# A change to a kernel

A Trainium2 kernel in raw Bass. Each change is traced through the code before it is run; then its result is given, and at the end why.

## The inputs

From the reference program:

~~~python
D_MODEL = 1024
BATCH = 1
SEQ = 512
DEPTH = 2
N_MIXERS = 3
N_A = len(range(0, DEPTH, N_MIXERS))
N_B = len(range(1, DEPTH, N_MIXERS))
N_C = len(range(2, DEPTH, N_MIXERS))
N_SUBLAYERS = 3
N_MOD = 3
CONV_WIDTH = 31
N_HEADS = 16
HEAD_DIM = D_MODEL // N_HEADS
Q_BLOCK = 128
POOL_WINDOWS = (2, 4, 8, 16)
POOL_GROUPS = len(POOL_WINDOWS)
POOL_GROUP_DIM = D_MODEL // POOL_GROUPS
D_FF = ((8 * D_MODEL // 3 + 127) // 128) * 128
EPS = 1e-6
kernel_name = "hybrid_conv_stickbreak_pool_macaron"
_drawn_inputs = setup_inputs
def setup_inputs(seed: int = 0) -> dict:
    key = jax.random.key(seed)
    ks = jax.random.split(key, 26)
    n = lambda k, shape, s: jax.random.normal(k, shape, jnp.float32) * s
    D, F, G = D_MODEL, D_FF, POOL_GROUP_DIM
    return {
        "x": n(ks[0], (BATCH, SEQ, D), 1.0),
        "c": n(ks[1], (BATCH, D), 1.0),
        "cond_w": n(ks[2], (D, D), D ** -0.5),
        "cond_b": n(ks[3], (D,), 0.02),
        "ada_w": n(ks[4], (DEPTH, D, N_SUBLAYERS * N_MOD * D), 0.1 * D ** -0.5),
        "ada_b": n(ks[5], (DEPTH, N_SUBLAYERS * N_MOD * D), 0.02),
        "norm_g": 1.0 + n(ks[6], (DEPTH, N_SUBLAYERS, D), 0.02),
        "ffn_w1": n(ks[7], (DEPTH, 2, D, F), D ** -0.5),
        "ffn_w3": n(ks[8], (DEPTH, 2, D, F), D ** -0.5),
        "ffn_w2": n(ks[9], (DEPTH, 2, F, D), F ** -0.5),
        "a_w_in": n(ks[10], (N_A, D, 2 * D), D ** -0.5),
        "a_b_in": n(ks[11], (N_A, 2 * D), 0.02),
        "a_dw": n(ks[12], (N_A, CONV_WIDTH, D), CONV_WIDTH ** -0.5),
        "a_dw_b": n(ks[13], (N_A, D), 0.02),
        "a_ln_g": 1.0 + n(ks[14], (N_A, D), 0.02),
        "a_ln_b": n(ks[15], (N_A, D), 0.02),
        "a_w_out": n(ks[16], (N_A, D, D), D ** -0.5),
        "a_b_out": n(ks[17], (N_A, D), 0.02),
        "b_w_qkv": n(ks[18], (N_B, D, 3 * D), D ** -0.5),
        "b_q_g": 1.0 + n(ks[19], (N_B, HEAD_DIM), 0.02),
        "b_k_g": 1.0 + n(ks[20], (N_B, HEAD_DIM), 0.02),
        "b_w_o": n(ks[21], (N_B, D, D), D ** -0.5),
        "p_w": n(ks[22], (N_C, POOL_GROUPS, G, G), G ** -0.5),
        "p_b": n(ks[23], (N_C, POOL_GROUPS, G), 0.02),
        "p_scale": 1.0 + n(ks[24], (N_C, D), 0.1),
    }
def setup_inputs(seed=0):
    import zlib
    import numpy as np
    out = dict(_drawn_inputs(seed))
    spreads = {}
    factors = {'cond_b': 8.0,
     'a_b_in': 4.394,
     'a_ln_g': 4.194,
     'a_ln_b': 4.71,
     'a_b_out': 2.816,
     'b_q_g': 8.0,
     'b_k_g': 22.63}
    for name, (base, spread) in spreads.items():
        noise = np.random.default_rng([zlib.crc32(name.encode()), seed]).standard_normal(out[name].shape)
        drawn = base * np.exp(spread * noise) if base else spread * noise
        out[name] = __import__('jax').numpy.asarray(drawn.astype(out[name].dtype))
    for name, factor in factors.items():
        out[name] = (out[name] * factor).astype(out[name].dtype)
    return out
~~~

## The kernel

This version passes the check below. Parts that the changes do not touch are left out, as marked.

~~~python
from contextlib import ExitStack
import numpy as np
import concourse.bass as bass
from concourse import mybir
F32 = mybir.dt.float32
F32R = mybir.dt.float32r
U32 = mybir.dt.uint32
ALU = mybir.AluOpType
ACT = mybir.ActivationFunctionType
P = 128
S = 512
D = 1024
F = 2816
KD = D // P
# ... lines 15 to 17 left out
PB = [5] * KD
TV = [W - 4 * b for b in PB]
# ... lines 20 to 29 left out
SLAB = KD * 2 * P
DOWN = HF * P
GW = 512
# ... lines 33 to 35 left out
N_UP = [0, 50, 88, 142]
N_DOWN = [n + KF for n in N_UP]
N_CONV = N_DOWN[0] + 2 * KD
N_OUT = N_CONV + KD
N_QKV = N_DOWN[2] + 2 * KD
N_WO = N_QKV + 12
assert N_UP[1] == N_OUT + 4 and N_UP[2] == N_DOWN[1] + 2 * KD and N_UP[3] == N_WO + 4
VEC = {}
_at = 0
for _name, _n in (("norm_g", 6 * KD), ("ada_b", 2 * 9 * KD), ("cond_b", KD), ("c", KD), ("b_in", 2 * KD),
                  ("dw_b", KD), ("ln_g", KD), ("ln_b", KD), ("b_out", KD), ("qk_g", 2)):
# ... lines 47 to 61 stand in the diff
        def sb(name, shape, dt=F32):
            return ctx.enter_context(nc.sbuf_tensor(name, shape, dt))
        def sem(name):
            return ctx.enter_context(nc.semaphore(name))
        x = sb("x", [P, KD, S])
        with nc.sbuf_tensor("stk0", [P, 6, S], F32R) as stk0:
            pass
        act_tmp = sb("act_tmp", [P, 2, S])
        with nc.sbuf_tensor("sq_tmp", [P, 2, S], F32) as sq_tmp:
            pass
        parts = sb("parts", [P, 2, S], F32R)
        ss = sb("ss", [P, S])
        ada_acc = sb("ada_acc", [P, GW])
        fac_hi, fac_lo = parts[:, 0, :], parts[:, 1, :]
        ident = sb("ident", [P, P])
        ones = sb("ones", [P, P])
# ... lines 78 to 81 left out
        e_pre = sb("e_pre", [P, KD])
        e_col = sb("e_col", [P, KD])
# ... lines 84 to 90 left out
        raw0 = sb("raw0", [P, SLAB])
        w0 = sb("w0", [P, 2, SLAB], F32R)
        raw = [raw0, None]
        wsp = [w0, None]
        with ExitStack() as scope:
            def ov(name, shape, dt=F32):
                return scope.enter_context(nc.sbuf_tensor(name, shape, dt))
            raw[1] = ov("raw1", [P, SLAB])
            wsp[1] = ov("w1", [P, 2, SLAB], F32R)
            ada_raw = ov("ada_raw", [P, 4, GW])
            g_hi = ov("g_hi", [P, KF, S], F32R)
            g_lo = ov("g_lo", [P, KF, S], F32R)
        with ExitStack() as scope:
            ov("pad_h", [P, 4 * SLAB + 2 * KF * S])
            h_hi = ov("h_hi", [P, KD, S], F32R)
# ... lines 106 to 112 stand in the diff
            u = ov("u", [P, 2, S + W - 1])
            v_odd = ov("v_odd", [P, S])
# ... lines 115 to 150 left out
        ps = ctx.enter_context(nc.psum_tensor("ps", [P, 8, S], F32))
        pair = [[ps[:, 0, :], ps[:, 1, :]], [ps[:, 2, :], ps[:, 3, :]]]
        down_ps = [ps[:, 4, :], ps[:, 5, :]]
        row = ps[:, 6, :]
        ada_ps = ps[:, 7, 0:8]
        ada_rows = ps[:, 7, 0:P].rearrange("p (n r) -> p n r", n=4)
        ada_t = ps[:, 7, P:2 * P]
        mean_row = ps[:, 7, :]
        pivot_row = ps[:, 6, :]
        ln_sq, ln_sum = ps[:, 4, 0:4], ps[:, 0, 0:4]
        pivot_ps = ps[:, 7, 0:4]
        pivot_col, off_sq = st[:, 24:28], st[:, 28:32]
# ... lines 163 to 169 stand in the diff
        con_s = sem("con_in")
        out_s = sem("out_written")
        ones_done = sem("ones_done")
        hi_done = sem("hi_done")
        lo_done = sem("lo_done")
# ... lines 175 to 181 stand in the diff
        e_done = sem("e_done")
        sq_done = sem("sq_done")
        ss_step = sem("ss_step")
# ... lines 185 to 194 left out
        gs_done = sem("gs_done")
# ... lines 196 to 204 left out
        shift_step = sem("shift_step")
        bias_sum = sem("bias_sum")
        bias_done = sem("bias_done")
        fac_kept = sem("fac_kept")
        u0_done = sem("u0_done")
        h_done = sem("h_done")
        h_odd_done = sem("h_odd_done")
# ... lines 212 to 260 left out
        def vcol(name, i, n=1):
            return vec[:, VEC[name] + i:VEC[name] + i + n]
        def mod(layer, sub, which, i=0, n=KD):
            at = ((layer * 3 + sub) * 3 + which) * KD + i
            return mods[:, at:at + n]
# ... lines 266 to 272 left out
        def restack(queue, c, groups):
# ... lines 274 to 277 left out
            for g in groups:
                for j in range(4):
                    at = TV[c] + PB[c] * j
                    queue.dma_start(u_blk[32 * j:32 * j + 32, c % 2, g, 0:n],
                                    u[32 * g:32 * g + 32, c % 2, at:at + n]).then_inc(ublk_s[c % 2], 16)
# ... lines 283 to 287 left out
            return 6 * m
        def entry(m):
# ... lines 290 to 295 stand in the diff
            return (sq_tmp if c % 4 >= 2 else act_tmp)[:, c % 2, :]
        @block.sync
        def _(sp):
            def load(n, src, cols=SLAB):
                if n >= 2:
                    sp.wait_ge(lo_done, n - 1)
                sp.dma_start(raw[n % 2][:, 0:cols], src).then_inc(raw_s[n % 2], 16)
# ... lines 303 to 311 left out
            def ffn_loads(j):
                nb = Q_BODIES[j]
# ... lines 314 to 323 left out
                for lo_i, hi_i in ((1, 7), (7, KD)) if j == 0 else ((1, KD),):
                    with sp.Fori(lo_i, hi_i) as i:
                        for s in range(2):
                            sp.wait_ge(lo_done, N_DOWN[j] + 2 * i - 1 + s)
                            sp.dma_start(raw[s][:, 0:DOWN], down_in[2 * KD * j + 2 * i + s, :, :]) \
                                .then_inc(raw_s[s], 16)
                        if hi_i == 7:
# ... lines 331 to 349 stand in the diff
            sp.wait_ge(x_done, KD)
            sp.dma_start(dw[:, :, :], dw_in).then_inc(dw_s, 16)
            sp.dma_start(dw_blk[:, :], dwb_in).then_inc(dw_s, 16)
            for c in range(KD):
                load(N_CONV + c + 2, mix_in[c + 2, :, :])
                restack(sp, c, (0, 1))
# ... lines 356 to 372 left out
            for c in range(KD):
                at, s_in = stk[c % 2], stk_s[c % 2]
# ... lines 375 to 399 left out
        def _(pool):
            pool.memset(eps_col, EPS).then_inc(ones_done, 1)
            pool.memset(ones[:, :], 1.0).then_inc(ones_done, 1)
            def squares(m, c):
                if c == 0 or c == KD - 1:
                    return
                pool.wait_ge(sq_done, KD * m + c + 1)
                if c > 1:
                    pool.wait_ge(ss_step, ss_steps(m) + c - 1)
                a = sq_tmp[:, 0, :] if c == 1 else ss[:, :]
                pool.tensor_tensor(ss[:, :], a, sq_tmp[:, c % 2, :], ALU.add).then_inc(ss_step, 1)
            def h_odds(m):
                for c in range(1, KD, 2):
# ... lines 413 to 420 stand in the diff
            h_odds(1)
            def v_add(c):
# ... lines 423 to 470 left out
        def _(act):
            def hi(n, cols=SLAB):
                act.wait_ge(raw_s[n % 2], 16 * (n // 2 + 1))
                if n >= 2:
                    act.wait_ge(slab_done, n - 1)
                act.activation(wsp[n % 2][:, 0, 0:cols], raw[n % 2][:, 0:cols], ACT.Copy).then_inc(hi_done, 1)
# ... lines 477 to 484 left out
            def root(m):
# ... lines 486 to 490 left out
                act.activation(st[:, 4:8], row[:, 0:4], ACT.Sqrt, bias=eps_col, scale=1.0 / D) \
                    .then_inc(sqrt_done, 1)
            def entry_high(m, c):
                if c == 0:
                    act.wait_ge(gs_done, (m if m < 2 else m - 1) + 1)
                act.activation(entry(m)[0][:, c, :], x[:, c, :], ACT.Copy, scale=gs[:, c:c + 1]).then_inc(ehi_done, 1)
# ... lines 497 to 503 stand in the diff
                            act.wait_ge(slab_done, FIRST[m] + 1)
                    shift = mod(layer, sub, 0, c, 1)
                    if c % 2:
                        act.activation(t_buf(c), t_buf(c), ACT.Identity, bias=shift).then_inc(hsum_done, 1)
                        act.wait_ge(hsum_done, h_odd_parts(m) + c // 2 + 1)
                        act.activation(h_hi[:, c, :], t_buf(c), ACT.Copy).then_inc(hhi_done, 1)
                    else:
                        act.activation(h_hi[:, c, :], t_buf(c), ACT.Identity, bias=shift).then_inc(hhi_done, 1)
# ... lines 512 to 521 stand in the diff
                    act.activation(tmp, pair[s][0], ACT.Silu).then_inc(silu_done, 1)
                act.wait_ge(g_full, KF * j + 2 * i + s + 1)
                act.activation(g_hi[:, 2 * i + s, :], tmp, ACT.Copy).then_inc(ghi_done, 1)
                if split:
                    act.wait_ge(raw_s[s], 16 * (N_UP[j] // 2 + 2) + 16 * i)
                    act.activation(wsp[s][:, 0, :], raw[s][:, :], ACT.Copy).then_inc(hi_done, 1)
            def ffn(j, m, nxt, last=False):
                nb = Q_BODIES[j]
# ... lines 530 to 539 left out
                for d in range(KD):
# ... lines 541 to 543 left out
                    elif not last:
                        hi(nxt)
                    if not last:
                        square(m, d, x[:, d, :], x_done, KD * max(0, m - 2) + d + 1)
                        entry_high(m, d)
                if not last:
                    hi(nxt + 1)
# ... lines 551 to 562 stand in the diff
            root(1)
            h_his(1, 0, 1)
            def distance(c):
                act.wait_ge(cen_done, c + 1)
# ... lines 567 to 574 stand in the diff
                    act.activation(act_tmp[:, c % 2, :], pair[c % 2][1], ACT.Sigmoid, bias=vcol("b_in", KD + c)) \
                        .then_inc(sig_done, 1)
                if c < KD - 1:
                    hi(N_CONV + c + 2)
# ... lines 579 to 680 left out
        def _(dve):
            def lo(n, cols=SLAB):
# ... lines 683 to 713 stand in the diff
            def factor(m):
                vv, sd, y0, y1 = st[:, 0:4], st[:, 4:8], st[:, 8:12], st[:, 16:20]
                if m == 2:
                    dve.wait_ge(stat_done, m + 1)
                    dve.wait_ge(off_step, 3)
                    dve.scalar_tensor_tensor(out=vv, in0=ln_sq, scalar=1.0 / D, in1=off_sq, op0=ALU.mult,
                                             op1=ALU.subtract).then_inc(vec_step, 1)
                    centre(2)
                    dve.wait_ge(sqrt_done, m + 1)
                else:
                    dve.wait_ge(sqrt_done, m + 1)
                    dve.tensor_scalar(vv, row[:, 0:4], 1.0 / D, EPS, ALU.mult, ALU.add).then_inc(vec_step, 1)
                dve.reciprocal(y0, sd).then_inc(vec_step, 1)
                dve.wait_ge(vec_step, 4 * m + 2)
                dve.tensor_tensor(y1, y0, y0, ALU.mult).then_inc(vec_step, 1)
                dve.wait_ge(vec_step, 4 * m + 3)
                dve.scalar_tensor_tensor(out=y1, in0=y1, scalar=-0.5, in1=vv, op0=ALU.mult, op1=ALU.mult) \
                    .then_inc(vec_step, 1)
                dve.wait_ge(vec_step, 4 * m + 4)
                dve.scalar_tensor_tensor(out=sd, in0=y1, scalar=1.5, in1=y0, op0=ALU.add, op1=ALU.mult) \
                    .then_inc(fac_step, 1)
                dve.wait_ge(fac_step, m + 1)
                dve.tensor_copy(st_r[:, :], sd).then_inc(facr_step, 1)
                for part in range(2):
                    if part == 1:
                        dve.tensor_tensor(y0, sd, f32(st_r[:, :]), ALU.subtract).then_inc(facr_step, 1)
                    dve.wait_ge(facr_step, 2 * m + part + 1)
                    dve.tensor_tensor(
                        (fac_hi, fac_lo)[part].rearrange("p (c m) -> p c m", c=4),
                        ident[:, :].rearrange("p (c m) -> p c m", c=1).broadcast_to((P, 4, P)),
# ... lines 744 to 750 stand in the diff
            def entry_low(m, c):
                dve.wait_ge(ehi_done, KD * ENTRY[m] + c + 1)
                e = entry(m)
                dve.scalar_tensor_tensor(out=e[1][:, c, :], in0=x[:, c, :], scalar=gs[:, c:c + 1],
                                         in1=f32(e[0][:, c, :]), op0=ALU.mult, op1=ALU.subtract).then_inc(elo_done, 1)
            def shift_sums(m):
                n = FIRST[m]
                dve.wait_ge(raw_s[0], 16 * (n // 2 + 1))
                for k in range(KD):
                    src, w = raw[0][:, 2 * k * P:2 * (k + 1) * P], mod(*MODS[m], 0, k, 1)
                    if k == 0:
                        dve.tensor_scalar(shift_acc, src, w, None, ALU.mult).then_inc(shift_step, 1)
                    else:
                        dve.wait_ge(shift_step, KD * ENTRY[m] + k)
                        dve.scalar_tensor_tensor(out=shift_acc, in0=src, scalar=w, in1=shift_acc, op0=ALU.mult,
                                                 op1=ALU.add).then_inc(shift_step, 1)
            def keep_bias(m):
                dve.wait_ge(bias_sum, ENTRY[m] + 1)
                if m == 1:
                    for b in range(2):
                        dve.tensor_tensor(b0[:, b:b + 1], bias_ps[:, b:b + 1], vcol("b_in", KD * b), ALU.add) \
                            .then_inc(bias_done, 1)
                    dve.drain().then_inc(bias_done, 1)
                else:
                    dve.tensor_copy(b0[:, :], bias_ps).then_inc(bias_done, 1)
            def first_factor(m, dst, src):
                if src is pair[0][0] or src is pair[0][1]:
                    dve.wait_ge(slab_done, FIRST[m] + 1)
# ... lines 779 to 793 stand in the diff
                        elif b >= 4:
                            dve.wait_ge(h_done, h_parts(m) + b // 2 - 1)
                        dve.scalar_tensor_tensor(out=t_buf(b), in0=x[:, b, :], scalar=gs[:, b:b + 1],
                                                 in1=row, op0=ALU.mult, op1=ALU.mult).then_inc(t_done, 1)
                    dve.wait_ge(hhi_done, KD * m + c + 1)
# ... lines 799 to 806 stand in the diff
                dve.wait_ge(gate_done, k)
            def x_add(d, src):
                dve.scalar_tensor_tensor(out=x[:, d, :], in0=src, scalar=gt[:, d:d + 1], in1=x[:, d, :],
                                         op0=ALU.mult, op1=ALU.add).then_inc(x_done, 1)
            def up_step(j, i, s, ada, split=True, take=True, first=None):
# ... lines 812 to 818 stand in the diff
                    dve.wait_ge(silu_done, f + 1)
                    dve.wait_ge(u0_done, 2 * ENTRY[first] + 2)
                    dve.scalar_tensor_tensor(out=tmp, in0=up_tmp[1], scalar=b0[:, 1:2], in1=tmp, op0=ALU.add,
                                             op1=ALU.mult).then_inc(g_full, 1)
                else:
                    dve.wait_ge(silu_done, f + 1)
                    dve.tensor_tensor(tmp, tmp, pair[s][1], ALU.mult).then_inc(g_full, 1)
                dve.wait_ge(ghi_done, f + 1)
                dve.tensor_tensor(g_lo[:, 2 * i + s, :], tmp, f32(g_hi[:, 2 * i + s, :]),
                                  ALU.subtract).then_inc(g_done, 1)
                if split:
                    dve.wait_ge(hi_done, n + 3)
                    dve.tensor_tensor(wsp[s][:, 1, :], raw[s][:, :], f32(wsp[s][:, 0, :]), ALU.subtract) \
                        .then_inc(lo_done, 1)
                else:
                    lo(N_DOWN[j] + s, DOWN)
                if ada:
                    q = Q_FFN[j] + i
                    if s == 0 and take:
                        ada_take(q - 1)
                    dve.wait_ge(ada_s, 16 * (2 * q - 11 + s))
# ... lines 840 to 851 stand in the diff
                            up_step(j, i, s, True)
                if nb < 10:
                    with dve.Fori(max(nb, 1), 10) as i:
                        for s in range(2):
                            up_step(j, i, s, False)
# ... lines 857 to 863 left out
                for d in range(KD):
# ... lines 865 to 876 left out
                    if j == 0 and 1 <= d <= 6:
# ... lines 878 to 881 left out
                        ada_half(q, s, ada_raw, ada_acc[:, :])
                if nb == 11:
                    ada_take(Q_FFN[j] + 10 if j else Q_DOWN + 2)
                if m:
                    entry_low(m, KD - 1)
# ... lines 887 to 908 stand in the diff
                b = slice(32 * j, 32 * j + 32)
                dve.tensor_copy(eye_blk[b, :], ident[b, b]).then_inc(eye_done, 1)
# ... lines 911 to 918 left out
            def taps(c, lo_t, hi_t):
                for t in range(lo_t, hi_t):
                    src = u[:, c % 2, t:t + S]
                    w = dw[:, c, t:t + 1]
                    dst = v[:, c, :] if t % 2 == 0 else v_odd[:, :]
# ... lines 924 to 936 left out
            def from_pivot(c):
                dve.wait_ge(pivot_done, 1)
                dve.wait_ge(v_done, c + 1)
                dve.scalar_tensor_tensor(out=prod[:, c, :], in0=pivot_row, scalar=-1.0 / (PIVOT * P), in1=v[:, c, :],
                                         op0=ALU.mult, op1=ALU.add).then_inc(cen_done, 1)
            first_factor(1, prod[:, 0, :], pair[0][1]).then_inc(u0_done, 1)
            first_factor(1, prod[:, 1, :], pair[0][0]).then_inc(u0_done, 1)
            for c in range(KD):
                dve.wait_ge(sig_done, c + 1)
                if c >= 2:
                    dve.wait_ge(ublk_s[c % 2], 256 * (c // 2))
# ... lines 948 to 954 stand in the diff
                dve.wait_ge(u_done, c + 1)
                taps(c, 0, 1)
                if c < KD - 1:
                    lo(N_CONV + c + 2)
# ... lines 959 to 1137 left out
        def _(pe):
# ... lines 1139 to 1142 left out
            def two_chunks(slot, banks, m=None, between=None, at_k=2):
                w = wsp[slot]
                for k in range(KD):
                    if k == at_k and between:
                        between()
                    at = [slice((2 * k + b) * P, (2 * k + b + 1) * P) for b in range(2)]
# ... lines 1149 to 1162 left out
                    for b in range(2):
                        last = pe.matmul(banks[b], w[:, 0, at[b]], h_lo[:, k, :], start=False, stop=(k == KD - 1),
                                         skip_group_check=True)
                return last
            def first_slab(m):
                hi_, lo_ = entry(m)
                w = wsp[0]
                if m in (3, 6):
                    pe.wait_ge(x_done, KD * (m - 2) + KD - 2)
# ... lines 1172 to 1180 stand in the diff
                        at = slice((2 * k + b) * P, (2 * k + b + 1) * P)
                        last = triple(pair[0][b], w[:, 0, at], w[:, 1, at], hi_[:, k, :], lo_[:, k, :],
                                      k == 0, k == KD - 1)
                    if k < KD - 1:
                        last.then_inc(e_used, 1)
                return last
            def bias_sums(m):
                pe.wait_ge(shift_step, KD * (ENTRY[m] + 1))
                if m in (1, 4):
                    pe.wait_ge(mod_done, (Q_DOWN + 2 if m == 1 else Q_FFN[1] + 10) + 1)
                for b in range(2):
                    last = pe.matmul(bias_ps[:, b:b + 1], shift_acc[:, b * P:(b + 1) * P], ones[:, 0:1], start=True,
                                     stop=True, skip_group_check=True)
                last.then_inc(bias_sum, 1)
            def two_chunks_in_turn(slot, banks):
                w = wsp[slot]
                for b in range(2):
                    for k in range(KD):
                        at = slice((2 * k + b) * P, (2 * k + b + 1) * P)
# ... lines 1200 to 1205 left out
            def sums(m):
                def add(src, first, sem_):
                    for c in range(4):
                        last = pe.matmul(row[:, c:c + 1], src[:, c * P:(c + 1) * P], ones[:, 0:1],
                                         start=(first and c == 0), stop=not first, skip_group_check=True)
                    if sem_ is not None:
                        last.then_inc(sem_, 1)
                pe.wait_ge(ss_step, ss_steps(m) + 6)
                add(ss, True, None)
                pe.wait_ge(sq_done, KD * m + KD)
                add(sq_tmp[:, 1, :], False, stat_done)
            def spread(m):
                pe.wait_ge(rdiag_done, 2 * m + 1)
                pe.matmul(row, ones_r[:, :], fac_hi, start=True, stop=False)
                pe.wait_ge(rdiag_done, 2 * m + 2)
                pe.matmul(row, ones_r[:, :], fac_lo, start=False, stop=True).then_inc(row_done, 1)
            def ada_reduce(q):
                pe.wait_ge(ada_step, 8 * q + (STEP0 - 40))
                for b in range(4):
                    last = pe.matmul(ada_rows[32 * b:32 * b + 32, :, :], ones[:, 0:32],
# ... lines 1226 to 1250 stand in the diff
                reduce_ = (lambda: ada_reduce(Q_FFN[j] + i - 1)) if ada and s == 1 else None
# ... lines 1252 to 1263 stand in the diff
                            up_step(j, i, s, None, True)
                if nb < 11:
                    with pe.Fori(nb + 1, 11) as i:
                        for s in range(2):
                            up_step(j, i, s, None, False)
                with pe.Fori(0, KD // 2) as i:
                    for s in range(2):
                        for half in range(2):
# ... lines 1272 to 1274 left out
                            for k in range(HF):
                                at = slice(k * P, (k + 1) * P)
# ... lines 1277 to 1279 left out
                            last.then_inc(slab_done, 1)
                    if j == 0:
                        ada_reduce(Q_DOWN - 1 + i)
                if j and nb == 11:
# ... lines 1284 to 1294 stand in the diff
                if c >= 2:
                    pe.wait_ge(u_done, c - 1)
                if c == 0:
                    first_slab(1).then_inc(slab_done, 1)
                    return
                two_chunks(c % 2, pair[c % 2], 1 if c == 1 else None, pivot if c == PIVOT + 1 else None, 4) \
                    .then_inc(slab_done, 1)
# ... lines 1302 to 1310 left out
            def conv_taps(c):
# ... lines 1312 to 1315 left out
                for t in range(PB[c]):
                    for g in range(4):
                        at = (g * PB[c] + t) * 32
                        last = pe.matmul(ps[32 * g:32 * g + 32, 4 + c % 2, :], taps_w[:, c % 2, at:at + 32],
                                         u_blk[:, c % 2, g, t:t + S], start=(t == 0), stop=(t == PB[c] - 1),
                                         skip_group_check=True)
# ... lines 1322 to 1363 left out
            for s in range(12):
# ... lines 1365 to 1370 left out
                else:
# ... lines 1372 to 1374 left out
                    for c in range(4):
                        dst = pair[s % 2][c // 2][:, 256 * (c % 2):256 * (c % 2) + 256]
                        for k in range(KD):
                            at = slice(2 * P * k, 2 * P * (k + 1))
# ... lines 1379 to 1390 left out
            def logits(t, p):
# ... lines 1392 to 1394 left out
                at = stk[c2 % 2]
# ... lines 1396 to 1406 left out
                for c in blocks:
                    keys = slice(P * c, P * (c + 1))
                    seen = slice(P * c, S)
                    for part in range(2):
                        last = pe.matmul(zps[:, span(base, c, P * c)], at[:, half, keys],
                                         at[:, 2 + 2 * half + part, seen], start=False, stop=False,
                                         skip_group_check=True)
# ... lines 1414 to 1518 left out
~~~

## The check

Each version is built for the chip and then run in the instruction-level simulator with its race detector on. The run must end, and the outputs must be finite and agree with the reference within bounds. A version can fail by a data race, a semaphore race, a deadlock, NaN or inf, wrong values, a read of memory that it has not written, or a refusal by the build. The simulator fills memory that was never written with NaN and refuses most reads of bytes that still belong to an earlier tile.

## Change 1, to the kernel above

~~~diff
--- before.py
+++ after.py
@@ -47,15 +47,17 @@
     VEC[_name] = _at
     _at += _n
 NVEC = _at
-START_ROWS = [6, 6, 6, 7, 7, 7]
-STEP0 = sum(START_ROWS)
+START = [0, 1, 4, 5, 2, 3]
+START_AT = [(0, 1), (2, 3), (4, 5), (6, 7), (8, 9), (0, 1)]
+START_USE = [1, 1, 1, 1, 1, 2]
+STEP0 = 1
 Q_FFN = [6, 20, 31]
 Q_BODIES = [11, 11, 7, 0]
 Q_DOWN = 17
-ENTRY = {1: 0, 3: 1, 4: 2, 5: 3, 6: 4}
-FIRST = {1: N_CONV, 3: N_UP[1], 4: N_UP[2], 5: N_QKV, 6: N_UP[3]}
-FFN_ENTRY = [None, 3, 4, 6]
-MODS = {1: (0, 1), 3: (0, 2), 4: (1, 0), 5: (1, 1), 6: (1, 2)}
+ENTRY = {0: 0, 1: 1, 3: 2, 4: 3, 5: 4, 6: 5}
+FIRST = {0: N_UP[0], 1: N_CONV, 3: N_UP[1], 4: N_UP[2], 5: N_QKV, 6: N_UP[3]}
+FFN_ENTRY = [0, 3, 4, 6]
+MODS = {0: (0, 0), 1: (0, 1), 3: (0, 2), 4: (1, 0), 5: (1, 1), 6: (1, 2)}
 def trunk(nc, x_in, up_in, down_in, mix_in, ada_in, vec_in, dw_in, dwb_in, con_in, ind_in, sel_in, out):
     ctx = ExitStack()
     with ctx:
@@ -106,7 +108,7 @@
             h_lo = ov("h_lo", [P, KD, S], F32R)
         with ExitStack() as scope:
             ov("pad_a", [P, 4 * SLAB])
-            stage = [ov(f"stage{i}", [P, 4, GW]) for i in range(6)]
+            stage = [ov(f"stage{i}", [P, 4, GW]) for i in range(10)]
         with ExitStack() as scope:
             ov("pad_b", [P, 4 * SLAB])
             v = ov("v", [P, KD, S])
@@ -163,7 +165,7 @@
         zps = ps[:, :, :].rearrange("p b s -> p (b s)")
         x_in_s = [sem(f"x_in{i}") for i in range(2)]
         vec_s = sem("vec_in")
-        stage_s = [sem(f"stage_in{i}") for i in range(6)]
+        stage_s = [sem(f"stage_in{i}") for i in range(10)]
         raw_s = [sem("raw0_in"), sem("raw1_in")]
         ada_s = sem("ada_in")
         dw_s = sem("dw_in")
@@ -175,7 +177,6 @@
         slab_done = sem("slab_done")
         half_done = sem("half_done")
         ada_step = sem("ada_step")
-        start_pe = sem("start_pe")
         ada_col = sem("ada_col")
         ada_sum = sem("ada_sum")
         mod_done = sem("mod_done")
@@ -290,6 +291,11 @@
             return (e_hi, e_lo) if m in (3, 6) else (h_hi, h_lo)
         shift_acc = act_tmp[:, 1, 0:2 * P]
         bias_ps = ps[:, 7, 16:18]
+        c_wide, e_wide = (ada_acc[:, 32 * KD * i:32 * KD * (i + 1)].rearrange("p (k r) -> p k r", r=32) for i in range(2))
+        def wide(ap):
+            return ap.rearrange("p (k r) -> p k r", r=1).broadcast_to((P, KD, 32))
+        def bias_steps(m):
+            return ENTRY[m] + 1 + (2 if m else 0)
         def qk_square(c):
             return (sq_tmp if c % 4 >= 2 else sq_qk)[:, c % 2, :]
         def t_buf(c):
@@ -331,19 +337,22 @@
                             load_ada(2 * Q_DOWN - 1 + i)
             sp.dma_start(vec[:, :], vec_in).then_inc(vec_s, 16)
             sp.dma_start(ident[:, :], con_in[:, 0, :]).then_inc(vec_s, 16)
-            for a in range(12):
-                g = a // 2 - 3
-                if a >= 6:
-                    sp.wait_ge(ada_step, sum(START_ROWS[:g]) + (START_ROWS[g] if a % 2 else 4))
-                if a >= 6 and a % 2:
-                    sp.wait_ge(start_pe, g + 1)
-                sp.dma_start(stage[a % 6][:, :, :].rearrange("p k n -> p (k n)"), ada_in[a, :, :]) \
-                    .then_inc(stage_s[a % 6], 16)
-                if a == 5:
-                    for i in range(2):
-                        sp.dma_start(x[:, 4 * i:4 * i + 4, :], x_in[:, 4 * i:4 * i + 4, :]).then_inc(x_in_s[i], 16)
-            for s in range(2):
-                load(N_UP[0] + s, up_in[s, :, :])
+            def load_group(n):
+                for s in range(2):
+                    b, a = START_AT[n][s], 2 * START[n] + s
+                    if START_USE[n] == 2:
+                        sp.wait_ge(ada_sum, 1)
+                    sp.dma_start(stage[b][:, :, :].rearrange("p k n -> p (k n)"), ada_in[a, :, :]).then_inc(stage_s[b], 16)
+            load_group(0)
+            load_group(1)
+            for i in range(2):
+                sp.dma_start(x[:, 4 * i:4 * i + 4, :], x_in[:, 4 * i:4 * i + 4, :]).then_inc(x_in_s[i], 16)
+            load(N_UP[0], up_in[0, :, :])
+            load_group(2)
+            load_group(3)
+            load(N_UP[0] + 1, up_in[1, :, :])
+            load_group(4)
+            load_group(5)
             ffn_loads(0)
             for c in range(2):
                 load(N_CONV + c, mix_in[c, :, :])
@@ -413,8 +422,6 @@
                     pool.wait_ge(hhi_done, KD * m + c + 1)
                     pool.tensor_tensor(h_lo[:, c, :], t_buf(c), f32(h_hi[:, c, :]), ALU.subtract) \
                         .then_inc(h_odd_done, 1)
-            for c in range(KD):
-                squares(0, c)
             h_odds(0)
             for c in range(KD):
                 squares(1, c)
@@ -497,7 +504,7 @@
             def h_his(m, layer, sub):
                 for c in range(KD):
                     act.wait_ge(t_done, KD * m + c + 1)
-                    if m and entry(m)[0] is h_hi:
+                    if entry(m)[0] is h_hi:
                         if c < KD - 1:
                             act.wait_ge(e_used, (KD - 1) * ENTRY[m] + c + 1)
                         else:
@@ -512,10 +519,10 @@
             def up_step(j, i, s, split=True, first=None):
                 n = N_UP[j] + 2 * i + s
                 tmp = act_tmp[:, s, :]
-                if first:
+                if first is not None:
                     tmp = up_tmp[0]
                     act.wait_ge(u0_done, 2 * ENTRY[first] + 1)
-                    act.wait_ge(bias_done, ENTRY[first] + 1)
+                    act.wait_ge(bias_done, bias_steps(first))
                     act.activation(tmp, tmp, ACT.Silu, bias=b0[:, 0:1]).then_inc(silu_done, 1)
                 else:
                     act.wait_ge(slab_done, n + 1)
@@ -551,12 +558,15 @@
             act.wait_ge(ones_done, 2)
             act.activation(st[:, 21:22], ones[:, 0:1], ACT.Silu)
             act.wait_ge(mod_done, 2)
+            act.activation(e_wide, wide(e_pre[:, :]), ACT.Silu).then_inc(e_done, 1)
             act.activation(e_col[:, :], e_pre[:, :], ACT.Silu).then_inc(e_done, 1)
             for c in range(KD):
                 square(0, c, x[:, c, :], x_in_s[c // 4], 16)
+            hi(N_UP[0])
             table()
+            for c in range(KD):
+                entry_high(0, c)
             root(0)
-            hi(N_UP[0])
             hi(N_UP[0] + 1)
             h_his(0, 0, 0)
             ffn(0, 1, N_CONV)
@@ -567,8 +577,8 @@
                 act.activation(prod[:, c, :], prod[:, c, :], ACT.Square).then_inc(sq_done, 1)
             for c in range(KD):
                 if c == 0:
-                    act.wait_ge(u0_done, 1)
-                    act.wait_ge(bias_done, 3)
+                    act.wait_ge(u0_done, 2 * ENTRY[1] + 1)
+                    act.wait_ge(bias_done, bias_steps(1))
                     act.activation(prod[:, 0, :], prod[:, 0, :], ACT.Sigmoid, bias=b0[:, 1:2]).then_inc(sig_done, 1)
                 else:
                     act.wait_ge(slab_done, N_CONV + c + 1)
@@ -683,31 +693,29 @@
                 dve.wait_ge(hi_done, n + 1)
                 dve.tensor_tensor(wsp[n % 2][:, 1, 0:cols], raw[n % 2][:, 0:cols], f32(wsp[n % 2][:, 0, 0:cols]), ALU.subtract) \
                     .then_inc(lo_done, 1)
-            def ada_half(q, s, buf, acc, rows=4):
-                for k in range(rows):
-                    a = (sum(START_ROWS[:q]) if isinstance(q, int) and q < 6 else 8 * q + (STEP0 - 48)) + 4 * s + k
-                    col = 4 * s + k
-                    w = e_col[:, col:col + 1] if not isinstance(q, int) or q >= 2 else vcol("c", col)
+            def ada_half(q, s, buf, acc):
+                for k in range(4):
+                    a = 8 * q + (STEP0 - 48) + 4 * s + k
+                    w = e_col[:, 4 * s + k:4 * s + k + 1]
                     if s == 0 and k == 0:
                         dve.tensor_scalar(acc, buf[:, k, :], w, None, ALU.mult).then_inc(ada_step, 1)
                     else:
                         dve.wait_ge(ada_step, a)
                         dve.scalar_tensor_tensor(out=acc, in0=buf[:, k, :], scalar=w, in1=acc, op0=ALU.mult,
                                                  op1=ALU.add).then_inc(ada_step, 1)
-            def ada_take(q):
-                dve.wait_ge(ada_sum, q + 1)
+            def ada_take(q, n=None):
+                n = q if n is None else n
+                dve.wait_ge(ada_sum, n + 1)
                 if isinstance(q, int) and q < 2:
                     dst, b = e_pre[:, 4 * q:4 * q + 4], vcol("cond_b", 4 * q, 4)
                 else:
                     dst = mods[:, :].rearrange("p (g n) -> p g n", n=4)[:, q - 2, :]
                     b = vcol("ada_b", 0, 144).rearrange("p (g n) -> p g n", n=4)[:, q - 2, :]
-                if not isinstance(q, int) or q >= 6:
-                    dve.transpose(ada_t, ps[:, 7, 0:P]).then_inc(ada_col, 1)
-                    dve.wait_ge(ada_col, q - 5)
-                    dve.tensor_tensor(dst, ada_t.rearrange("p (n r) -> p n r", n=4)[:, :, 0], b, ALU.add) \
-                        .then_inc(mod_done, 1)
-                    return
-                dve.tensor_tensor(dst, ada_ps.rearrange("p (n b) -> p n b", b=2)[:, :, 0], b, ALU.add).then_inc(mod_done, 1)
+                dve.transpose(ada_t, ps[:, 7, 0:P]).then_inc(ada_col, 1)
+                dve.wait_ge(ada_col, n + 1)
+                dve.tensor_tensor(dst, ada_t.rearrange("p (n r) -> p n r", n=4)[:, :, 0], b, ALU.add).then_inc(mod_done, 1)
+            def start_take(n):
+                ada_take(START[n], n)
             def centre(c):
                 dve.scalar_tensor_tensor(out=v[:, c, :], in0=mean_row, scalar=-1.0 / D, in1=v[:, c, :], op0=ALU.mult,
                                          op1=ALU.add).then_inc(vc_done, 1)
@@ -744,7 +752,7 @@
                         (f32(st_r[:, :]), y0)[part].rearrange("p (c m) -> p c m", m=1).broadcast_to((P, 4, P)),
                         ALU.mult).then_inc(rdiag_done, 1)
             def gains(m, layer, sub):
-                dve.wait_ge(mod_done, 2 + 18 * layer + 6 * sub + 4)
+                dve.wait_ge(mod_done, 2 + 18 * layer + 6 * sub + 4 if m else 4)
                 dve.scalar_tensor_tensor(out=gs[:, :], in0=mod(layer, sub, 1), scalar=1.0,
                                          in1=vcol("norm_g", (3 * layer + sub) * KD, KD), op0=ALU.add,
                                          op1=ALU.mult).then_inc(gs_done, 1)
@@ -779,15 +787,20 @@
                 dve.wait_ge(fac_kept, ENTRY[m] + 1)
                 return dve.tensor_tensor(dst, src, ss[:, :], ALU.mult)
             def h_lows(m, layer, sub):
+                factor(m)
+                if m == 0:
+                    start_take(4)
+                lo(FIRST[m] + 1)
                 if m:
-                    factor(m)
-                    lo(FIRST[m] + 1)
                     keep_bias(m)
-                else:
-                    gains(m, layer, sub)
                 dve.wait_ge(gs_done, (m if m < 2 else m - 1) + 1)
                 dve.wait_ge(row_done, m + 1)
                 for c in range(0, KD, 2):
+                    if m == 0 and c == 0:
+                        dve.wait_ge(mod_done, 5)
+                    if m == 0 and c == 4:
+                        start_take(5)
+                        dve.wait_ge(mod_done, 6)
                     for b in (c, c + 1):
                         if b >= 4 and b % 2:
                             dve.wait_ge(h_odd_done, h_odd_parts(m) + b // 2 - 1)
@@ -799,8 +812,11 @@
                     dve.scalar_tensor_tensor(out=h_lo[:, c, :], in0=t_buf(c), scalar=mod(layer, sub, 0, c, 1),
                                              in1=f32(h_hi[:, c, :]), op0=ALU.add, op1=ALU.subtract) \
                         .then_inc(h_done, 1)
-                if m:
-                    dve.tensor_copy(ss[:, :], row).then_inc(fac_kept, 1)
+                dve.tensor_copy(ss[:, :], row).then_inc(fac_kept, 1)
+                if m == 0:
+                    dve.wait_ge(h_odd_done, 3)
+                    shift_sums(0)
+                    keep_bias(0)
             def gate(layer, sub, k, factor_):
                 dve.wait_ge(mod_done, 2 + 18 * layer + 6 * sub + 6)
                 dve.tensor_scalar(gt[:, :], mod(layer, sub, 2), 1.0, factor_, ALU.add, ALU.mult).then_inc(gate_done, 1)
@@ -812,7 +828,7 @@
                 n = N_UP[j] + 2 * i + s
                 f = KF * j + 2 * i + s
                 tmp = act_tmp[:, s, :]
-                if first:
+                if first is not None:
                     tmp = up_tmp[0]
                     first_factor(first, up_tmp[0], pair[0][0]).then_inc(u0_done, 1)
                     first_factor(first, up_tmp[1], pair[0][1]).then_inc(u0_done, 1)
@@ -840,12 +856,8 @@
                     ada_half(q, s, ada_raw, ada_acc[:, :])
             def ffn(j, k, layer, sub, nxt, last=False, m=None):
                 nb = Q_BODIES[j]
-                if nb:
-                    for s in range(2):
-                        up_step(j, 0, s, True, take=False, first=FFN_ENTRY[j] if s == 0 else None)
-                elif FFN_ENTRY[j]:
-                    for s in range(2):
-                        up_step(j, 0, s, False, first=FFN_ENTRY[j] if s == 0 else None)
+                for s in range(2):
+                    up_step(j, 0, s, bool(nb), take=False, first=FFN_ENTRY[j] if s == 0 else None)
                 if nb:
                     with dve.Fori(1, min(nb, 10)) as i:
                         for s in range(2):
@@ -887,22 +899,24 @@
             dve.wait_ge(ones_done, 2)
             dve.tensor_copy(ones_r[:, :], ones[:, :]).then_inc(ones_done, 1)
             dve.wait_ge(vec_s, 32)
-            for q in range(6):
-                if q == 2:
-                    ada_take(1)
-                    dve.wait_ge(e_done, 1)
-                dve.wait_ge(stage_s[2 * q % 6], 16 * (q // 3 + 1))
-                ada_half(q, 0, stage[2 * q % 6], act_tmp[:, q % 2, :])
-                if q == 5:
-                    factor(0)
-                if q >= 1 and q != 2:
-                    ada_take(q - 1)
-                dve.wait_ge(stage_s[(2 * q + 1) % 6], 16 * (q // 3 + 1))
-                ada_half(q, 1, stage[(2 * q + 1) % 6], act_tmp[:, q % 2, :], rows=START_ROWS[q] - 4)
+            dve.tensor_copy(c_wide, wide(vcol("c", 0, KD))).then_inc(ada_step, 1)
+            start_take(0)
+            start_take(1)
+            dve.wait_ge(e_done, 2)
+            for c in range(1, KD - 1):
+                dve.wait_ge(sq_done, c + 1)
+                if c > 1:
+                    dve.wait_ge(ss_step, c - 1)
+                a = sq_tmp[:, 0, :] if c == 1 else ss[:, :]
+                dve.tensor_tensor(ss[:, :], a, sq_tmp[:, c % 2, :], ALU.add).then_inc(ss_step, 1)
             lo(N_UP[0])
-            ada_take(5)
+            start_take(2)
+            start_take(3)
+            gains(0, 0, 0)
+            dve.wait_ge(gs_done, 1)
+            for c in range(KD):
+                entry_low(0, c)
             h_lows(0, 0, 0)
-            lo(N_UP[0] + 1)
             ffn(0, 1, 0, 0, N_CONV, m=1)
             h_lows(1, 0, 1)
             for j in range(4):
@@ -948,7 +962,7 @@
                     dve.wait_ge(tap_one, c - 1)
                 value, bias, gate_ = pair[c % 2][0], vcol("b_in", c), act_tmp[:, c % 2, :]
                 if c == 0:
-                    dve.wait_ge(u0_done, 2)
+                    dve.wait_ge(u0_done, 2 * ENTRY[1] + 2)
                     value, bias, gate_ = prod[:, 1, :], b0[:, 0:1], prod[:, 0, :]
                 dve.scalar_tensor_tensor(out=u[:, c % 2, W - 1:], in0=value, scalar=bias, in1=gate_, op0=ALU.add,
                                          op1=ALU.mult).then_inc(u_done, 1)
@@ -1172,9 +1186,12 @@
                 for k in range(KD):
                     if k == 2:
                         sums(m)
+                    if k == 4 and m == 0:
+                        start_group(4)
                     if k == 5:
                         spread(m)
-                        bias_sums(m)
+                        if m:
+                            bias_sums(m)
                     pe.wait_ge(ehi_done, KD * ENTRY[m] + k + 1)
                     pe.wait_ge(elo_done, KD * ENTRY[m] + k + 1)
                     for b in range(2):
@@ -1226,25 +1243,22 @@
                                      ada_acc[:, :].rearrange("p (n b r) -> p n b r", n=4, b=4)[:, :, b, :],
                                      start=True, stop=True, skip_group_check=True)
                 last.then_inc(ada_sum, 1)
-            def start_group(q, between=None):
-                if q == 2:
+            def start_group(n):
+                if n == 0:
+                    pe.wait_ge(ada_step, 1)
+                if n == 2:
                     pe.wait_ge(e_done, 1)
-                pe.wait_ge(stage_s[(2 * q + 1) % 6], 16 * (q // 3 + 1))
-                if q >= 1:
-                    pe.wait_ge(mod_done, q)
-                w = stage[(2 * q + 1) % 6]
-                for c in range(4):
-                    for k in range(START_ROWS[q] - 4, 4):
-                        b = e_col[:, 4 + k:5 + k] if q >= 2 else vcol("c", 4 + k)
-                        last = pe.matmul(ada_ps[:, 2 * c:2 * c + 1], w[:, k, c * P:(c + 1) * P], b,
-                                         start=(c == 0 and k == START_ROWS[q] - 4), stop=False, skip_group_check=True)
-                last.then_inc(start_pe, 1)
-                if between:
-                    between()
-                pe.wait_ge(ada_step, sum(START_ROWS[:q + 1]))
-                for c in range(4):
-                    last = pe.matmul(ada_ps[:, 2 * c:2 * c + 1], act_tmp[:, q % 2, c * P:(c + 1) * P], ones[:, 0:1],
-                                     start=False, stop=True, skip_group_check=True)
+                if n >= 1:
+                    pe.wait_ge(mod_done, n)
+                for s in range(2):
+                    at = START_AT[n][s]
+                    pe.wait_ge(stage_s[at], 16 * START_USE[n])
+                    w = stage[at][:, :, :].rearrange("p k (n b r) -> p k n b r", n=4, b=4)
+                    for k in range(4):
+                        for b in range(4):
+                            last = pe.matmul(ada_rows[32 * b:32 * b + 32, :, :],
+                                             (c_wide if n < 2 else e_wide)[:, 4 * s + k, :], w[:, k, :, b, :],
+                                             start=(s == 0 and k == 0), stop=(s == 1 and k == 3), skip_group_check=True)
                 last.then_inc(ada_sum, 1)
             def up_step(j, i, s, m, ada):
                 pe.wait_ge(lo_done, N_UP[j] + 2 * i + s + 1)
@@ -1252,12 +1266,13 @@
                 two_chunks(s, pair[s], m, reduce_).then_inc(slab_done, 1)
             def ffn(j, m):
                 nb = Q_BODIES[j]
-                if m:
-                    pe.wait_ge(lo_done, N_UP[j] + 1)
-                    first_slab(m).then_inc(slab_done, 1)
-                else:
-                    up_step(j, 0, 0, m, False)
-                up_step(j, 0, 1, m if m else None, False)
+                pe.wait_ge(lo_done, N_UP[j] + 1)
+                first_slab(m).then_inc(slab_done, 1)
+                if m == 0:
+                    start_group(5)
+                up_step(j, 0, 1, m, False)
+                if m == 0:
+                    bias_sums(0)
                 if nb:
                     with pe.Fori(1, min(nb + 1, 11)) as i:
                         for s in range(2):
@@ -1284,11 +1299,11 @@
                     ada_reduce(Q_FFN[j] + 10)
             pe.wait_ge(ones_done, 3)
             pe.wait_ge(vec_s, 32)
-            for q in range(4):
-                start_group(q)
-            sums(0)
-            start_group(4)
-            start_group(5, lambda: spread(0))
+            for n in range(4):
+                start_group(n)
+            pe.wait_ge(lo_done, 1)
+            for _ in range(8):
+                pe.matmul(down_ps[1], w0[:, 0, 0:P], w0[:, 0, 0:S], start=True, stop=True, skip_group_check=True)
             ffn(0, 0)
             def conv_in(c):
                 pe.wait_ge(lo_done, N_CONV + c + 1)
~~~

### Trace

1. Hunks in order.
- Constants: START, START_AT and START_USE are added, STEP0 goes from 39 to 1, and `ENTRY`, `FIRST`, `MODS` and `FFN_ENTRY` gain m=0.
- `stage` and `stage_s` grow from 6 to 10; `start_pe` is removed.
- `c_wide` and `e_wide` are views of `ada_acc`; `bias_steps` is new.
- SP: new load order through `load_group`.
- Pool: `squares(0, c)` is removed.
- ACT: `h_his` waits on `e_used` for m=0 too; `e_wide` Silu, early `hi(N_UP[0])` and `entry_high(0, c)` are added; the `bias_done` and `u0_done` counts change.
- DVE: `ada_half` and `ada_take` are simplified, the square sums move here, and `h_lows(0)` gets factor, takes, `shift_sums(0)` and `keep_bias(0)`.
- PE: `first_slab(0)` holds group 4, then come group 5 and `bias_sums(0)`; `start_group` is rewritten; eight warm-up matmuls go to bank 5.

2. Space. A stage tile is 4*512*4 = 8 KiB. `pad_a` is 4*2048*4 = 32 KiB, so stages span 32 to 112 KiB of the overlay. The up loop covers 22 chunks, so `pad_h` spans 32 + 88 = 120 KiB and `h_hi` starts past the stages. `raw1`, `w1` and `ada_raw` fill 0 to 32 KiB. Stages overlap only `g_hi` and `g_lo` in that layout.

3. Can `g_hi` be written while group 5 reads stages 0 and 1? ACT's first `g_hi` write follows its wait for `bias_done` at `bias_steps(0)` = 1. That needs `bias_sum`, which PE raises after `start_group(5)`. The Trainium skill's TensorE page says matmuls complete in program order, so the reads are over. The refill of stages 0 and 1 waits for `ada_sum` 1, the end of group 0.

4. Group maths. Stationary `c_wide[:, 4*s+k, :]` is [128,32], moving is [128,4,32], and output is 32 partitions by 128 columns in quadrant b. Each quadrant starts with `start` at s=0, k=0. PSUM zero regions are per bank and quadrant, so the four groups do not clear each other. The 32x32 transpose puts output n*128+32b+r at partition 32b+r, column 32n. `[:, :, 0]` takes it, in the same layout as `ada_reduce`.

5. Group order: START = [0,1,4,5,2,3]. After n=3 the scale columns are ready, and `gains` waits for `mod_done` 4. Shift columns 0 to 3 come with n=4 and 4 to 7 with n=5. DVE waits for 5 before t_buf(0) and 6 before t_buf(4). ACT reads the shift after `t_done`, so it inherits both.

6. Counters. `ada_step` is 1 after `c_wide`; q=6, k=1 waits for 8*6+1-48+1 = 2, which is met by c_wide plus row 0. `ada_reduce(6)` waits for 9 = 1+8. `ada_col` for q=6 waits for 7, after six starts. `bias_done`: m=0 gives 1, m=1 gives 3 more (4 = 1+1+2), m=3 gives 5 = 2+1+2. These agree.

7. Deadlock in the new start? PE in `first_slab(0)`: k=2 sums needs `ss_step` 6 from DVE, made before the entries. k=4 runs group 4 with `mod_done` 4. k=5 spread needs `factor(0)`, which needs `root(0)`, which needs the sums. DVE takes group 4 after factor, and PE has issued it before spread. At c=4 DVE waits for `ada_sum` 6; PE reaches group 5 after `first_slab`, needing `mod_done` 5 and the refilled stages 0 and 1. No cycle.

8. Aliases of `sq_tmp` and `parts`: `factor(0)` writes `fac_hi` after `sqrt_done`, hence after the sums read `sq_tmp`. `t_buf(2)` follows `row_done`. `shift_acc` is `act_tmp[:, 1]`, the bytes of `t_buf(5)`; `dve.wait_ge(h_odd_done, 3)` covers the Pool reads of c=1,3,5. ACT's s=1 Silu overwrites `shift_acc` only after its earlier `bias_done` wait. `ada_half(6)` overwrites `e_wide` after DVE saw `ada_sum` 6.

9. Entries in `h_hi` and `h_lo`: ACT overwrites chunk c<7 after `e_used` c+1 and chunk 7 after the slab. DVE and Pool write `h_lo` after `hhi_done`. Ordered.

10. `shift_sums(0)` reads `raw[0][:, 2*k*P:2*(k+1)*P]`, which must be up slab 0. Who may overwrite `raw[0]`? DVE order is `lo(N_UP[0])`, takes 2 and 3, `gains`, entries, then `h_lows(0)`: factor, take 4, `lo(1)`, all eight chunks, and only then `shift_sums(0)`. So `lo_done` is 1 long before the first read and 2 before it as well. SP's rule for reusing a raw buffer is `if n >= 2: sp.wait_ge(lo_done, n - 1)`: slab 2, in `raw[0]`, needs only `lo_done` 1. After `load_group(5)`, whose one wait is `ada_sum` 1, SP enters `ffn_loads(0)`.

11. Could slab 2's load be held by something else? The first lines of `ffn_loads` are left out. The printed down-load branch there also gates raw buffers on `lo_done`. The load must be the second on `raw_s[0]`, since ACT's up_step(0,0,0) waits for 16*(0//2+2) = 32 before splitting slab 2. It cannot wait for the first `ada_half`, because DVE needs `hi_done` 3 (slab 2 split) before it. A wait on `ada_step` at the new STEP0 is met at once. `raw_s[0]` >= 16 in `shift_sums` only shows that slab 0 arrived; it holds off no later load. The base design never read raw slab 0 after its `lo`, so nothing there had to guard this.

12. Consequence: the SP DMA writes `raw0` with slab 2 while DVE reads it over eight steps, or before. No semaphore goes from `shift_step` to that load in any printed line. The values would also be wrong, since W1's shift product would use slab 2.

13. Rest: warm-up matmuls read `w0[:, 0]` after `lo_done` 1 and write bank 5, which is idle. `bias_sums(0)` writes bank 7 columns 16 and 17 after group 5 was taken, and `keep_bias(0)` precedes the next `ada_step` that frees `ada_reduce`. Both are ordered.

14. Weighing: the only fault found is the read of `raw[0]` in `shift_sums(0)` after `lo_done` has freed it. It is met in the first sublayer on every schedule, and the detector should report it before values are compared. The remaining doubt is the unseen opening of `ffn_loads`. The forecast is a data race.

Verdict before the run: it fails with a data race (chance of passing: 6 in 100).

### Result

The version failed with a data race.

~~~text
RaceCondition: Single-core race (core 0)
READ(raw0) without proper synchronization with prior op WRITE(raw0) that updates raw0_in to 32, but this READ only waited on raw0_in >= 16. The prior op is SDMA packets on HWDGE queue of SP (qSPDynamicHW) engines 0,1,2,3,4,5,6,7,8,9,10,11,12,13,14,15 (#18 on engine 0).
Prior Instruction I-88 :  SP DMACopy out=[dt.float32@raw0_set:[[2048, 128], [1, 2048]], R64[SP_bcreg0_lo:SP_bcreg0_hi]] in=[dt.float32@up_d_set:R[SP_tmp_86][[2048, 128], [1, 2048]], R64[SP_bcreg0_lo:SP_bcreg0_hi]] queue=qSPDynamicHW mode=Copy oob_is_err=True cce_op=AluOpType.bypass single_packet=False ant_dge_precooked=True  update:S[raw0_in]+=16
Current Instruction I-2511 : DVE TensorScalarPtr wait:S[raw0_in]>=16 out=[dt.float32@act_tmp_set+512:[[1024, 128], [1, 256]]] in=[dt.float32@raw0_set:[[2048, 128], [1, 256]], dt.float32@mods_set:[[144, 128], [1, 1]]] op0=AluOpType.mult reverse0=False op1=AluOpType.bypass reverse1=False apply_transpose=False is_tensor_scalar_addr=False is_scalar_tensor_tensor=False is_tensor_tensor_scan=False negate_second_output=False  update:S[shift_step]++1
~~~

## Trying a fix

Steps 10 to 12 found it: I-88 is SP's load that takes `raw0_in` to 32, and I-2511 is the first read in `shift_sums(0)`, which waits only for 16. SP must wait for the eighth `shift_step` before `ffn_loads(0)`; moving the sums earlier fails, as they need group 5's shift columns.

~~~diff
--- before.py
+++ after.py
@@ -354,4 +354,5 @@
             load_group(4)
             load_group(5)
+            sp.wait_ge(shift_step, KD)
             ffn_loads(0)
             for c in range(2):
~~~

`ENTRY[0]` is 0, so `shift_sums(0)` raises `shift_step` to `KD`, and its last read precedes every load in `ffn_loads(0)`. The new risk is a deadlock: the sums need slabs 0 and 1, the ten stages and `x`, all issued before the wait, and group 5 follows `first_slab`, so no cycle appears. Later increments come from the same engine in order. What remains is a hidden fault in left-out lines or in the new bias counts. Chance of passing: 77 in 100.

The patched version passed the check.

The pass confirms that the read race is gone, that no second fault showed, and that the deadlock named as a risk does not occur; the patched version was not run on a chip. The patch cures the fault: the first load that reuses `raw0` now comes after the last read in `shift_sums(0)`. The wait need only stand before that load, not before all of `ffn_loads(0)`. SP issues in program order, so the loads behind that one are held in either place; whether another load stands in front of it turns on the left-out opening of `ffn_loads`.

## Why change 1 failed

The deciding rule is about bytes: a read and a write of the same bytes must be ordered one way or the other. SP's `lo_done` rule, as `load` prints it, puts slab 2's load after `lo`, not after the late reads in `shift_sums(0)`. Under that rule the increment of `raw0_in` to 32 follows the counted one to 16, through `hi` and `lo`, so the count of the wait is not what races; the bytes of `raw0` are. Before the change `lo` was the last reader of up slab 0, so that rule was enough.

A chip could give wrong values too (not run): the Trainium skill's architecture page calls unsynchronised access to one memory a real hazard.

The trace in hindsight. The forecast was right, and by the true cause. Steps 10 and 12 decided it. Step 11 rested partly on the left-out opening of `ffn_loads`; the failed run settles that doubt, since no unseen wait ordered the reload against the read. Step 12's wrong values were not seen, because the detector stopped the run first. The patched version's pass agrees with step 14, which named one fault only.

To carry over. When a change adds a late reader of a staging buffer, find what frees the buffer for its next load and check that the load waits for the new read, by that semaphore or by another. A wait that the wanted data arrived does not hold off the next load.
